# A change to a kernel

A Trainium2 kernel in raw Bass. Each change is traced through the code before it is run; then its result is given, and at the end why.

## The inputs

From the reference program:

~~~python
D_MODEL = 1024
BATCH = 1
SEQ = 256
DEPTH = 2
GRID_W = 64
CTX_LEN = 256
EPS = 1e-6
N_HEADS = 8
HEAD_DIM = 64
V_DIM = 2 * HEAD_DIM
QK_W = N_HEADS * 2 * HEAD_DIM
ATTN_W = N_HEADS * V_DIM
ROPE_HALF = HEAD_DIM // 2
ROPE_BASE = 10000.0
Q_BLOCK = 128
POOL_SIZES = (2, 4, 8, 16)
N_POOL_GROUPS = 4
POOL_W = D_MODEL
POOL_G = POOL_W // N_POOL_GROUPS
CONV_W = D_MODEL
CONV_K = 3
N_BRANCH = 3
N_MOD = 6
N_KEYS = 128
N_EXPERTS = N_KEYS * N_KEYS
PEER_HEADS = 8
PEER_TOPK = 16
PEER_QDIM = 256
PEER_HALF = PEER_QDIM // 2
PEER_CHUNK = 128
Q_OFF = 0
K_OFF = Q_OFF + QK_W
V_OFF = K_OFF + QK_W
POOL_OFF = V_OFF + ATTN_W
CIN_OFF = POOL_OFF + POOL_W
CB_OFF = CIN_OFF + CONV_W
CC_OFF = CB_OFF + CONV_W
GATE_OFF = CC_OFF + CONV_W
IN_W = GATE_OFF + N_BRANCH * D_MODEL
PLE_DIM = 256
MIX_WIDTH = D_MODEL
RET_HEAD_DIM = 128
RET_HEADS = (MIX_WIDTH // 2) // RET_HEAD_DIM
RET_WIDTH = RET_HEADS * RET_HEAD_DIM
MOBA_HEAD_DIM = 128
MOBA_WIDTH = MOBA_HEADS * MOBA_HEAD_DIM
def setup_inputs(seed=0):
    out = dict(first_inputs(seed))
    for name, value in second_inputs(seed + 1).items():
        if name != "x":
            out[name + "_2"] = value
    return out
def setup_inputs(seed=0):
    import zlib
    import numpy as np
    out = dict(_drawn_inputs(seed))
    spreads = {}
    factors = {'q_norm_g': 5.734,
     'k_norm_g': 5.631,
     'lam_vecs': 2.861,
     'attn_norm_g': 4.069,
     'pool_scale': 3.441,
     'norm_g_2': 2.954,
     'ret_norm_g_2': 6.261,
     'q_norm_g_2': 8.0,
     'k_norm_g_2': 8.0,
     'ple_norm_g_2': 15.82}
    for name, (base, spread) in spreads.items():
        noise = np.random.default_rng([zlib.crc32(name.encode()), seed]).standard_normal(out[name].shape)
        drawn = base * np.exp(spread * noise) if base else spread * noise
        out[name] = __import__('jax').numpy.asarray(drawn.astype(out[name].dtype))
    for name, factor in factors.items():
        out[name] = (out[name] * factor).astype(out[name].dtype)
    return out
~~~

## The kernel

This version passes the check below. Parts that the changes do not touch are left out, as marked.

~~~python
import math
from contextlib import ExitStack
import numpy as np
import concourse.bass as bass
from concourse import mybir
F32 = mybir.dt.float32
U32 = mybir.dt.uint32
ALU = mybir.AluOpType
ACT = mybir.ActivationFunctionType
AX_X = mybir.AxisListType.X
P = 128
BANK = 512
D = 1024
KC = D // P
SEQ = 256
NT = 2
N_HEADS, HEAD_DIM = 8, 64
GRID_W = 64
EPS = 1e-6
# ... lines 20 to 31 left out
class Counts:
# ... lines 33 to 37 left out
    def at(self, key):
# ... lines 39 to 42 left out
    def inc(self, ins, *key):
        self.n += self.step
        ins.then_inc(self.sem, self.step)
        if key:
            self.counts.put(key, self.n)
        return self.n
class Lane:
# ... lines 50 to 55 left out
    def inc(self, ins, *key):
        self.last = self.ops.inc(ins, *key)
# ... lines 58 to 61 left out
    def wait_ge(self, of, *key):
        signal = of.ops if isinstance(of, Lane) else of
        self.until(signal, signal.counts.at(key))
# ... lines 65 to 69 left out
    def mark(self, *key):
        self.ops.counts.put(key, max(self.ops.n, 1))
# ... lines 72 to 86 left out
class Kernel:
    def __init__(self, nc, ctx, counts, dram):
# ... lines 89 to 95 left out
        self.sp = Lane("sp", nc.sync, signal("sp_ops", 1))
# ... lines 97 to 101 left out
        self.bmod_in = signal("b_mod_landed", 16)
# ... lines 103 to 121 left out
        self.xT = sb("xT", KC, BANK)
        self.w = [sb(f"w{s}", KC * BANK) for s in range(2)]
        self.big = sb("big", 4, 4 * D)
        self.merged = sb("merged", 4, D)
# ... lines 126 to 128 left out
        self.ident = sb("ident", P)
        self.rope = sb("rope", 2, 4, 32)
        self.small = sb("small", 640)
        self.tmp2 = sb("tmp2", 4, BANK)
        self.mrow = sb("mrow", BANK)
        self.smallu = sb("smallu", 96, dt=U32)
        self.ps = ctx.enter_context(nc.psum_tensor("ps", [P, 8, BANK], F32))
# ... lines 136 to 141 stand in the diff
        return self.big[:, tile, 3 * D:4 * D]
    def end(self, lane, stage):
        lane.mark("end", stage, lane.name)
    def after(self, lane, stage):
        for e in self.engines:
            lane.wait_ge(e, "end", stage, e.name)
# ... lines 148 to 150 left out
        for dst, src in parts[:-1]:
# ... lines 152 to 159 left out
    def linear_sp(self, sp, name, chunks, source, kc=KC, last=0):
        for c in range(chunks):
            self.load_w(sp, c % 2, [(self.wk(c % 2, kc), source(c))], (name, "mm", c, last), name, c)
    def linear_pe(self, pe, name, lhs, tiles, chunks, out, kc=KC, rows=P, flip=0):
# ... lines 164 to 174 left out
    def transposed_pe(self, pe, name, src, n_tiles, banks=8):
        for tile in range(n_tiles):
            for half in range(2):
                i = 2 * tile + half
                if i >= banks:
                    pe.wait_ge(self.act, name, "turned", i - banks)
                for j in range(4):
                    ins = pe.e.transpose(self.ps[:, i % banks, j * P:(j + 1) * P], src(tile)[:, (4 * half + j) * P:(4 * half + j + 1) * P],
                                         self.ident[:, :])
                pe.inc(ins, name, "turn", i)
    def transposed_act(self, act, name, n_tiles, dst, banks=8):
        for i in range(2 * n_tiles):
            act.wait_ge(self.pe, name, "turn", i)
            tile, k0 = i // 2, 4 * (i % 2)
            act.inc(act.e.copy(dst[:, k0:k0 + 4, tile * P:(tile + 1) * P],
                               self.ps[:, i % banks, :].rearrange("p (k t) -> p k t", k=4)), name, "turned", i)
    def norm_sp(self, sp, name, slots, g_row, mods):
        self.load_row(sp, slots[0], g_row, name, 0)
        if mods is not None:
            self.load_row(sp, slots[1], mods(1), name, 1)
            self.load_row(sp, slots[2], mods(0), name, 2)
    def norm_act(self, act, name, tiles):
        junk = self.tmp[:, 0:2, :].rearrange("p a b -> p (a b)")
        for i, tile in enumerate(tiles):
            act.inc(act.x.activation(junk, self.h[:, tile, :], ACT.Square, accum_out=self.small[:, 8 + i:9 + i]))
        act.mark(name, "squares")
    def norm_pool(self, pool, name, n, col=8):
        s = self.small[:, col:col + n]
        pool.wait_ge(self.dve, name, "mean")
        pool.inc(pool.e.tensor_tensor(s, s, self.minus_half.broadcast_to((P, n)), ALU.pow), name, "rstd")
    def norm_dve(self, dve, name, tiles, dst, slots, modulated):
        n = len(tiles)
        gain = None
        if slots is not None:
            gain, shift = self.bc[:, slots[0], :], self.bc[:, slots[2], :]
            dve.wait_ge(self.row_in[slots[0]], "row", name, 0)
        if modulated:
            dve.wait_ge(self.row_in[slots[1]], "row", name, 1)
            dve.wait_ge(self.row_in[slots[2]], "row", name, 2)
            dve.inc(dve.x.scalar_tensor_tensor(out=gain, in0=self.bc[:, slots[1], :], scalar=1.0, in1=gain, op0=ALU.add, op1=ALU.mult))
        s = self.small[:, 8:8 + n]
        dve.wait_ge(self.act, name, "squares")
        dve.inc(dve.x.tensor_scalar(s, s, 1.0 / D, EPS, ALU.mult, ALU.add), name, "mean")
        dve.wait_ge(self.pool, name, "rstd")
        for i, tile in enumerate(tiles):
            rstd = self.small[:, 8 + i:9 + i]
            if gain is None:
                dve.inc(dve.x.tensor_scalar(dst(i), self.h[:, tile, :], rstd, None, ALU.mult))
                continue
            dve.inc(dve.x.scalar_tensor_tensor(out=dst(i), in0=self.h[:, tile, :], scalar=rstd, in1=gain, op0=ALU.mult, op1=ALU.mult))
            if modulated:
                dve.inc(dve.x.tensor_tensor(dst(i), dst(i), shift, ALU.add))
        dve.mark(name, "normed")
# ... lines 228 to 231 left out
        for dst, src in [(self.rope[:, :, :, :], d["rope"]), (self.small[:, 312:316], d["mask"]),
                         (self.h[:, 0:2, :], d["x"].rearrange("b (t p) d -> p (b t) d", p=P))]:
# ... lines 234 to 243 left out
        g = (12 * l + c) % 3
        return g, slice(32 + 32 * g, 34 + 32 * g)
# ... lines 246 to 251 stand in the diff
            self.load_w(sp, c % 2, [(self.wk(c % 2), self.columns("w_mod", l, c))], ("mod", l, c), "mod", l, c)
    def mods_stored(self, sp, l, rows):
        for r in rows:
            for c in (2 * r, 2 * r + 1):
                sp.wait_ge(self.mods_out[self.mod_place(l, c)[0]], "mods", l, c)
    def mods_pe(self, pe, l, chunks, bank=7):
        cT = self.small[:, 32:48]
        for c in chunks:
            n, (g, at) = 12 * l + c, self.mod_place(l, c)
            pe.wait_ge(self.w_in[c % 2], "w", "mod", l, c)
            if n >= 3:
                pe.wait_ge(self.act, "mod copied", n - 3)
            for k in range(KC):
# ... lines 265 to 279 stand in the diff
    def mod_dve(self, dve):
        cT, sg = self.small[:, 32:48], self.small[:, 64:80]
        dve.wait_ge(self.act, "c tanh")
        dve.inc(dve.x.tensor_scalar(sg, sg, 0.5, 0.5, ALU.mult, ALU.add))
# ... lines 284 to 288 left out
    def norm_rope_dve(self, dve, l, tile, scratch):
# ... lines 290 to 293 left out
        dve.wait_ge(self.gain_in, "qk gain", l)
# ... lines 295 to 297 left out
        dve.wait_ge(self.pool, "rope", l, tile, "rstd")
# ... lines 299 to 302 left out
    def k_norm_dve(self, dve, l, tile, scratch):
# ... lines 304 to 309 left out
        dve.wait_ge(self.pool, "rope", l, tile, "rstd")
# ... lines 311 to 317 left out
    def norm_rope_pool(self, pool, l, tile):
        n = 32 if tile < 2 else 16
        ss = self.small[:, 256:256 + n]
        pool.wait_ge(self.dve, "rope", l, tile, "mean")
# ... lines 322 to 341 left out
    def project_act(self, act, name, tiles, first, chunks, flip=0):
        nb = len(tiles)
        for c in range(chunks):
            for i, tile in enumerate(tiles):
                at = (first(tile) + c) * BANK
# ... lines 347 to 451 left out
    def gated_dve(self, dve, l, branch, tiles, product, first, scale_row=None, beside=None):
        name, n = ("gated", l, branch), len(tiles)
        for c in range(2):
            cols = slice(c * BANK, (c + 1) * BANK)
            for i, tile in enumerate(tiles):
# ... lines 457 to 461 left out
                src = self.big[:, tile, cols]
                if product:
                    src = self.ps[:, 4 + i, :]
# ... lines 465 to 472 left out
    def pool_sp(self, sp, l, project):
        band = self.bc[:, 4:6, :].rearrange("p a (w t) -> p a w t", w=4)
        self.band_in.inc(sp.e.dma_start(band, self.d["band"]), "band", l)
        self.load_row(sp, 3, self.d["pool_scale"][l:l + 1, :], "pool scale", l)
        if project:
            self.linear_sp(sp, f"pool{l}", 2, lambda c: self.w_cols(l, POOL_OFF + c * BANK), last=1)
        self.gated_sp(sp, l, 1, "pool")
    def pool_pe(self, pe, l, streams, project):
        tiles = list(range(2 * streams))
# ... lines 482 to 495 left out
        tiles = list(range(2 * streams))
# ... lines 497 to 507 left out
    def pool_dve(self, dve, l, streams):
        dve.wait_ge(self.row_in[3], "row", "pool scale", l)
# ... lines 510 to 525 left out
    def att_pe(self, pe, l):
        units = self.att_units()
        nu = len(units)
        bank = lambda n: 2 * ((n + 2) % 4)
        for pair in range(N_HEADS // 2):
# ... lines 531 to 535 left out
            for s in range(2):
                first = pair * 256 + s * P
                bank_free(2 * s)
                for i in range(2):
                    for tl in range(4 if i else 2):
                        src = self.k_at(tl) if i else self.big[:, tl, 0:D]
                        ins = pe.e.transpose(self.ps[:, 2 * s + i, tl * P:(tl + 1) * P], src[:, first:first + P], self.ident[:, :])
                    pe.inc(ins, *key, "turn", s, i)
            def scores(n):
                s, q = units[n]
                b = bank(n)
                pe.wait_ge(self.act, *key, "turned", s, 1)
                if b < 4:
                    pe.wait_ge(self.act, *key, "turned", b // 2, 1)
# ... lines 550 to 579 left out
    def att_act(self, act, l):
        units = self.att_units()
        nu = len(units)
        bank = lambda n: 2 * ((n + 2) % 4)
        scale = HEAD_DIM ** -0.5
# ... lines 585 to 587 left out
        for pair in range(N_HEADS // 2):
# ... lines 589 to 594 left out
            def exponentials(n):
# ... lines 596 to 601 left out
                for i in range(2):
                    act.inc(act.e.activation(st["e"][:, i, :], self.ps[:, b + i, :], ACT.Exp, bias=st["m"][:, i:i + 1],
                                             scale=scale, accum_out=st["m"][:, 2 + i:3 + i]))
# ... lines 605 to 621 left out
    def att_dve(self, dve, l):
        units = self.att_units()
        nu = len(units)
        bank = lambda n: 2 * ((n + 2) % 4)
        scale = HEAD_DIM ** -0.5
# ... lines 627 to 659 left out
    def att_norm_dve(self, dve, l):
# ... lines 661 to 663 left out
        dve.wait_ge(self.gain_in, "attn gain", l)
# ... lines 665 to 668 left out
        for tile in range(n):
# ... lines 670 to 672 left out
            dve.inc(dve.x.tensor_scalar(ss, ss, 1.0 / P, EPS, ALU.mult, ALU.add), "att norm", l, tile, "mean")
            dve.wait_ge(self.pool, "att norm", l, tile, "rstd")
            dve.inc(dve.x.tensor_tensor(o, o, ss.unsqueeze(2).broadcast_to((P, 8, P)), ALU.mult))
            dve.inc(dve.x.tensor_tensor(o, o, g.unsqueeze(1).broadcast_to((P, 8, P)), ALU.mult))
    def att_norm_pool(self, pool, l):
        ss = self.small[:, 256:264]
        for tile in range(2):
            pool.wait_ge(self.dve, "att norm", l, tile, "mean")
            pool.inc(pool.e.tensor_tensor(ss, ss, self.minus_half.broadcast_to((P, 8)), ALU.pow), "att norm", l, tile, "rstd")
    def residual_sp(self, sp, name, weight, l, last):
        self.linear_sp(sp, name, 2, lambda c: self.columns(weight, l, c), last=last)
    def residual_dve(self, dve, name, tiles, gate_rows):
        nb = len(tiles)
        for c in range(2):
            cols = slice(c * BANK, (c + 1) * BANK)
            for i, tile in enumerate(tiles):
                hh, bank = self.h[:, tile, cols], self.ps[:, c * nb + i, :]
                dve.wait_ge(self.pe, name, "mm", c, i)
                if gate_rows is None:
                    dve.inc(dve.x.tensor_tensor(hh, hh, bank, ALU.add), name, "out", c, i)
                    continue
                t = self.tmp[:, tile % 2, :]
                dve.inc(dve.x.tensor_tensor(t, bank, gate_rows(tile)[:, cols], ALU.mult), name, "out", c, i)
                dve.inc(dve.x.tensor_tensor(hh, hh, t, ALU.add))
# ... lines 697 to 718 stand in the diff
    def mix_sp(self, sp, l):
        self.after(sp, ("att", l))
        self.mods_stored(sp, l, range(2, 6))
        self.load_row(sp, 0, self.mod_row(l, 0)(2), "gate2", l, 0)
        self.norm_sp(sp, f"norm2{l}0", (3, 4, 5), self.d["norm2_g"][l:l + 1, :], self.mod_row(l, 0, 3))
        self.gated_sp(sp, l, 0, None)
        self.residual_sp(sp, f"mix{l}", "w_out", l, 1)
# ... lines 726 to 751 stand in the diff
        self.end(pe, ("att", 0))
        self.mix_pe(pe, 0, [0, 1])
    def mix_pe(self, pe, l, tiles):
# ... lines 755 to 758 left out
        self.transposed_pe(pe, f"mT{l}", lambda t: self.merged[:, t, :], len(tiles))
        pe.wait_ge(self.act, f"mT{l}", "turned", 2 * len(tiles) - 1)
        self.linear_pe(pe, f"mix{l}", self.lhs, tiles, 2, self.dve)
# ... lines 762 to 787 stand in the diff
        self.end(act, ("att", 0))
        self.mix_act(act, 0, [0, 1])
    def mix_act(self, act, l, tiles):
        self.after(act, ("att", l))
        act.wait_ge(self.dve, "att normed", l)
# ... lines 793 to 795 left out
        self.transposed_act(act, f"mT{l}", len(tiles), self.xT)
# ... lines 797 to 804 stand in the diff
        self.gated_dve(dve, 0, 2, [0, 1], "conv", True)
        self.end(dve, "convolved0")
        self.after(dve, "convolved0")
# ... lines 808 to 813 left out
    def mix_dve(self, dve, l, tiles):
        self.att_norm_dve(dve, l)
        dve.mark("att normed", l)
        self.gated_dve(dve, l, 0, tiles, None, False)
        self.end(dve, f"attended{l}")
        dve.wait_ge(self.row_in[0], "row", "gate2", l, 0)
# ... lines 820 to 827 stand in the diff
        self.end(pool, "pooled0")
        self.end(pool, ("att", 0))
        self.att_norm_pool(pool, 0)
        self.end(pool, "attended0")
# ... lines 832 to 838 stand in the diff
        convT = self.bb[:, :].rearrange("p (k t) -> p k t", k=KC)[:, :, 0:SEQ]
# ... lines 840 to 846 left out
        self.pool_sp(sp, 1, False)
        self.after(sp, "pooled1")
        self.att_sp(sp, 1)
        self.mix_sp(sp, 1)
# ... lines 851 to 859 stand in the diff
        pe.wait_ge(self.act, "kv1", "out", 3, 1)
# ... lines 861 to 870 left out
    def layer1_act(self, act):
        self.after(act, "peer01")
# ... lines 873 to 879 stand in the diff
        self.end(act, "convolved1")
# ... lines 881 to 885 left out
        self.end(act, ("att", 1))
# ... lines 887 to 893 stand in the diff
        dve.wait_ge(self.act, "kv1", "out", 3, 1)
# ... lines 895 to 914 left out
    def aheadT(self):
        return self.merged[:, 2:4, :].rearrange("p a b -> p (a b)").rearrange("p (k t) -> p k t", k=KC)
    def ahead_w(self):
# ... lines 918 to 940 stand in the diff
        self.norm_pool(pool, "norm10", 2)
# ... lines 942 to 944 left out
        for turn in range(KC):
# ... lines 946 to 951 left out
    def ahead_pe(self, pe):
        xT, place = self.aheadT(), self.ahead_place()
        proj_w, conv_w = self.ahead_w()
        for turn in range(KC):
# ... lines 956 to 967 left out
            for n, g in enumerate((2, 0, 1)):
                if n == 1:
                    pe.wait_ge(self.act, "ahead", "copied", turn)
# ... lines 971 to 975 left out
    def ahead_act(self, act):
        place = self.ahead_place()
        for turn in range(KC):
# ... lines 979 to 986 left out
            act.wait_ge(act, "ahead", "copied", turn)
            dst = self.d["ahead"].rearrange("t p n -> p t n")[:, :, turn * BANK:(turn + 1) * BANK]
# ... lines 989 to 1001 left out
        for turn in range(KC):
# ... lines 1003 to 1015 left out
    def side_plan(self, name, stages, first, last):
        total = sum(time for _, time, _ in stages)
        plan, at, n = {"emptied": []}, first, 0
        for stage, time, by in stages:
# ... lines 1020 to 1022 left out
            at, n = at + length, n + len(by)
        self.plans[name] = plan
    def slot(self, name, stage, share, lag=0):
        at, length, _ = self.plans[name][stage]
# ... lines 1027 to 1038 left out
    def side_linear_sp(self, sp, name, stage, chunks, source, slots=(0, 1)):
# ... lines 1040 to 1056 left out
    def side_copied_act(self, act, name, stage, chunks, dst, n_all=None):
# ... lines 1058 to 1073 left out
    def side_gated_pe(self, pe, name, stage, product, lhs, turned, ready=None):
# ... lines 1075 to 1110 left out
    def side_gated_act(self, act, name, stage, product, sg, free):
        parts = 2 if product else 1
        for c in range(2):
            for i in range(2):
# ... lines 1115 to 1117 left out
                if c:
                    act.wait_ge(self.dve, name, stage, "merged", c - 1, i)
# ... lines 1120 to 1123 left out
    def side_gated_dve(self, dve, name, stage, product, sg, merged, src, first, scale_row=None):
# ... lines 1125 to 1201 left out
    def ctx_views(self):
# ... lines 1203 to 1206 left out
        turned = lambda a: a.rearrange("p (k t) -> p k t", k=KC)
        units = [w1[:, 1024 + 1024 * u:2048 + 1024 * u] for u in range(2)]
        return dict(early=turned(early), q=lambda i: early[:, i * D:(i + 1) * D], k=lambda i: self.big[:, 2 + i, 2 * D:3 * D],
                    v=lambda i: self.big[:, 2 + i, 3 * D:4 * D], xT=turned(self.tmp2[:, :, :].rearrange("p a b -> p (a b)")),
                    merged=[self.merged[:, 2 + i, :] for i in range(2)], sg=[tmp[:, i * BANK:(i + 1) * BANK] for i in range(2)],
# ... lines 1212 to 1216 left out
                    gain=self.small[:, 512:576], ss=self.small[:, 256:288], att_gain=self.small[:, 128:256])
# ... lines 1218 to 1224 left out
    def ctx_sp(self, sp):
# ... lines 1226 to 1235 left out
        sp.wait_ge(self.dve, name, "gate0", "merged", 1, 1)
        self.band_in.inc(sp.e.dma_start(v["band"], self.d["band"]), "ctx band")
        self.side_gated_sp(sp, name, 0, "gate1", 1, "pool")
        sp.wait_ge(self.dve, name, "gate1", "merged", 1, 1)
        self.load_row(sp, 5, self.mod_row(0, 1)(2), "ctx gate2")
        self.side_linear_sp(sp, name, "mix", 2, lambda c: self.columns("w_out", 0, c))
    def ctx_pe(self, pe):
# ... lines 1243 to 1245 left out
        pe.wait_ge(self.act, "ctx xT")
# ... lines 1247 to 1257 left out
        for n in range(4):
            yield self.slot(name, "turn", n / 4)
            if n == 0:
                pe.wait_ge(self.dve, name, "gate1", "merged", 1, 1)
# ... lines 1262 to 1294 left out
    def ctx_dve(self, dve):
# ... lines 1296 to 1302 left out
        dve.wait_ge(self.row_in[5], "row", "ctx pool scale")
# ... lines 1304 to 1314 left out
    def ctx_pool(self, pool):
        name, v = "ctx", self.ctx_views()
        yield self.slot(name, "att", 0.02, 5)
        pool.wait_ge(self.dve, name, "q mean")
        pool.inc(pool.e.tensor_tensor(v["ss"], v["ss"], self.minus_half.broadcast_to((P, 32)), ALU.pow), name, "q rstd")
        yield self.slot(name, "gate0", 0.02, 10)
        pool.wait_ge(self.dve, name, "o mean")
        pool.inc(pool.e.tensor_tensor(v["ss"][:, 0:16], v["ss"][:, 0:16], self.minus_half.broadcast_to((P, 16)), ALU.pow), name, "o rstd")
    def ctx_q_norm_dve(self, dve):
# ... lines 1324 to 1333 left out
        for n in range(4):
            yield self.slot(name, "att", 0.1, 3)
            dve.wait_ge(self.gain_in, "ctx q gain")
            dve.wait_ge(self.pool, name, "q rstd")
            dve.inc(dve.x.tensor_tensor(q(n), q(n), v["ss"][:, 8 * n:8 * n + 8].unsqueeze(2).broadcast_to((P, 8, 64)), ALU.mult))
            dve.inc(dve.x.tensor_tensor(q(n), q(n), v["gain"].unsqueeze(1).broadcast_to((P, 8, 64)), ALU.mult))
# ... lines 1340 to 1389 left out
    def ctx_att_act(self, act):
        name, v = "ctx", self.ctx_views()
        bank = lambda u: self.side_bank(name, "att", 3 * (u // 2) + 1 + u % 2)
# ... lines 1393 to 1397 left out
        for u in range(16):
# ... lines 1399 to 1406 left out
            for a in range(2):
                act.inc(act.e.activation(v["e"][i][:, a, :], self.ps[:, bank(u), a * SEQ:(a + 1) * SEQ], ACT.Exp, bias=v["m"][i][:, a:a + 1],
                                         scale=HEAD_DIM ** -0.5, accum_out=v["m"][i][:, 2 + a:3 + a]))
# ... lines 1410 to 1418 left out
    def ctx_att_dve(self, dve):
        name, v = "ctx", self.ctx_views()
        scale, lam = HEAD_DIM ** -0.5, self.small[:, 80:84]
# ... lines 1422 to 1448 left out
    def peer_views(self):
# ... lines 1450 to 1453 left out
        v = dict(cand=flat[:, 0:256], cand2=flat[:, 256:512], hot=flat[:, 512:1024].rearrange("p (i k j) -> p i k j", i=2, k=TOPK),
# ... lines 1455 to 1463 left out
                 xT=self.tmp2[:, :, :].rearrange("p a b -> p (a b)").rearrange("p (k t) -> p k t", k=KC),
# ... lines 1465 to 1534 left out
        for at, (kind, e) in enumerate(self.peer_order()):
# ... lines 1536 to 1569 left out
        for at, (kind, e) in enumerate(self.peer_order()):
# ... lines 1571 to 1633 left out
        dve.inc(dve.x.scalar_tensor_tensor(out=g2, in0=g2, scalar=1.0, in1=x, op0=ALU.add, op1=ALU.mult), name, "weights", part)
# ... lines 1635 to 1654 left out
    def peer_dve(self, dve, l, stream, ahead=False):
        name, p = f"peer{l}{stream}", self.peer_views()
        dve.wait_ge(self.pe, f"{name} xT", "turn", 3)
# ... lines 1658 to 1663 left out
        for at, (kind, e) in enumerate(self.peer_order()):
# ... lines 1665 to 1673 left out
            if k == 0:
                if step % 2:
                    dve.wait_ge(self.pe, name, "experts turned", part)
# ... lines 1677 to 1698 left out
        for at, (kind, e) in enumerate(order):
# ... lines 1700 to 1718 left out
    def bias_sp(self, sp):
# ... lines 1720 to 1726 left out
        turned = self.merged[:, 2:4, :]
        for qt in range(2):
            src = bass.AP(self.d["line"].tensor, SEQ - (qt + 1) * P, [[1, P], [BANK, 4], [1, SEQ]])
# ... lines 1730 to 1742 left out
        self.bias = self.big[:, 2, 2048:4096]
# ... lines 1744 to 1752 left out
    def second_setup_act(self, act):
        self.after(act, "peer10")
        b4 = self.bias.rearrange("p (h q k) -> p h q k", h=4, q=2)
        for qt in range(2):
            for a in range(2):
                act.wait_ge(self.pe, "bias mm", qt, a)
                act.inc(act.e.copy(b4[:, 2 * a:2 * a + 2, qt, :], self.ps[:, 2 * qt + a, :].rearrange("p (h k) -> p h k", h=2)), "bias", qt, a)
    def second_setup_pool(self, pool):
        b4 = self.bias.rearrange("p (h q k) -> p h q k", h=4, q=2)
        for qt in range(2):
            pool.wait_ge(self.act, "bias", qt, 1)
# ... lines 1764 to 1766 left out
        part, turn, s = c // 4, (c % 4) // 2, c % 2
# ... lines 1768 to 1787 left out
    def second_pe(self, pe, i):
# ... lines 1789 to 1791 left out
        pe.wait_ge(self.dve, f"norm2nd{i}", "normed")
        self.transposed_pe(pe, f"x2T{i}", mixed, 2)
        pe.wait_ge(self.act, f"x2T{i}", "turned", 3)
# ... lines 1795 to 1802 left out
        pe.wait_ge(self.act, f"m2T{i}", "turned", 3)
        self.linear_pe(pe, f"out2{i}", self.lhs, [0, 1], 2, self.dve)
        pe.wait_ge(self.dve, f"norm ple{i}", "normed")
        self.transposed_pe(pe, f"g2T{i}", mixed, 2)
        pe.wait_ge(self.act, f"g2T{i}", "turned", 3)
# ... lines 1808 to 1852 left out
    def second_dve(self, dve, i):
# ... lines 1854 to 1861 left out
        dve.wait_ge(self.gain_in, "qk gain 2", i)
        dve.wait_ge(self.tables_in, "tables 2")
        dve.wait_ge(self.act, f"in2{i}", "out", 3, 1)
        for t in range(2):
# ... lines 1866 to 1869 left out
            dve.inc(dve.x.tensor_scalar(ss, ss, 1.0 / P, EPS, ALU.mult, ALU.add), "qk 2", i, t, "mean")
            dve.wait_ge(self.pool, "qk 2", i, t, "rstd")
# ... lines 1872 to 1887 left out
        mean = [self.small[:, 392 + 4 * t:396 + 4 * t] for t in range(2)]
        sq = [self.tmp[:, t, :].rearrange("p (s d) -> p s d", d=P) for t in range(2)]
        dve.wait_ge(self.row_in[4], "row", "ret gain", i)
        for t in range(2):
# ... lines 1892 to 1894 left out
            dve.wait_ge(self.act, "centred squares", i, t)
            dve.inc(dve.x.reduce_sum(ss[:, 4 * t:4 * t + 4], sq[t], AX_X))
        dve.inc(dve.x.tensor_scalar(ss, ss, 1.0 / P, EPS, ALU.mult, ALU.add), "ret norm", i, "mean")
        dve.wait_ge(self.pool, "ret norm", i, "rstd")
# ... lines 1899 to 1908 left out
        dve.wait_ge(self.row_in[3], "row", "ple gain", i)
        s = self.small[:, 8:10]
        dve.wait_ge(self.act, "ple squares", i)
        dve.inc(dve.x.tensor_scalar(s, s, 1.0 / D, EPS, ALU.mult, ALU.add), "ple norm", i, "mean")
        dve.inc(dve.x.tensor_scalar(gate, gate, 0.5, 0.5, ALU.mult, ALU.add))
        dve.wait_ge(self.pool, "ple norm", i, "rstd")
# ... lines 1915 to 1920 left out
    def power_pool(self, pool, s, n, *key):
        pool.wait_ge(self.dve, *key, "mean")
        pool.inc(pool.e.tensor_tensor(s, s, self.minus_half.broadcast_to((P, n)), ALU.pow), *key, "rstd")
# ... lines 1924 to 1945 left out
    def heads2_pe(self, pe, i):
        for pair in range(RET_HEADS // 2):
# ... lines 1948 to 1957 left out
            for s in range(2):
                T = self.w[s][:, 1024:2048].rearrange("p (b n) -> p b n", b=2)
                pe.wait_ge(self.act, *key, "turned", s, 1)
# ... lines 1961 to 1987 left out
    def heads2_act(self, act, i):
        for pair in range(RET_HEADS // 2):
            key = ("heads", i, pair)
            for s in range(2):
                T = self.w[s][:, 1024:2048].rearrange("p (b n) -> p b n", b=2)
# ... lines 1993 to 2011 left out
    def heads2_dve(self, dve, i):
        for pair in range(RET_HEADS // 2):
# ... lines 2014 to 2028 left out
            for s in range(2):
# ... lines 2030 to 2033 left out
                dve.inc(dve.x.tensor_tensor(sm3, sm3, mx[:, 4:6].unsqueeze(2).broadcast_to((P, 2, 256)), ALU.mult), *key, "a", s)
    def program_sp(self):
        sp = self.sp
# ... lines 2037 to 2043 stand in the diff
        self.peer_sp(sp, 0, 1, self.mod_row(0, 1))
# ... lines 2045 to 2047 left out
        self.peer_sp(sp, 1, 0, self.mod_row(1, 0))
# ... lines 2049 to 2051 left out
        self.stored.inc(sp.e.dma_start(self.d["out"].rearrange("b (t p) d -> p (b t) d", p=P), self.h[:, 0:2, :]), "out")
        sp.wait_ge(self.stored, "out")
# ... lines 2054 to 2060 stand in the diff
        self.ahead_prep_pe(pe)
        self.after(pe, "ahead ready")
# ... lines 2063 to 2069 left out
        pe.wait_ge(self.act, "bias", 1, 1)
        self.second_pe(pe, 0)
        self.second_pe(pe, 1)
    def program_act(self):
        act = self.act
        self.mod_act(act)
# ... lines 2076 to 2082 stand in the diff
        self.after(act, "ahead ready")
        self.norm_act(act, "norm201", [2, 3])
# ... lines 2085 to 2184 left out
def host_arrays(inputs):
# ... lines 2186 to 2191 left out
    w = np.asarray(inputs["w_in"])[:, :, CIN_OFF:GATE_OFF].reshape(L, KC, P, 3, KC, P).transpose(0, 4, 2, 1, 3, 5)
    a["w_conv"] = np.ascontiguousarray(w).reshape(L, KC, P, 3 * D)
    w = np.asarray(inputs["pool_w"]).reshape(L, 4, 2, P, 256).transpose(0, 3, 1, 2, 4)
    a["pool_w"] = np.ascontiguousarray(w).reshape(L, P, 8 * 256)
# ... lines 2196 to 2201 stand in the diff
    a["u"] = np.ascontiguousarray(inputs["peer_u"]).reshape(L * N_EXPERTS, D)
    a["v"] = np.ascontiguousarray(inputs["peer_v"]).reshape(L * N_EXPERTS, D)
    a["pT"] = np.ascontiguousarray(np.asarray(inputs["p_2"])[:, 0].transpose(0, 2, 1))
    a.update(tables())
    return a
def program(nc, arrays, known):
    dram = {n: nc.dram_tensor(f"in_{n}", a.shape, mybir.dt.from_np(a.dtype), kind="ExternalInput").ap() for n, a in arrays.items()}
    dram["mods"] = nc.dram_tensor("mods", (2, 2, 6 * D), F32).ap()
    dram["ahead"] = nc.dram_tensor("ahead", (NT, P, 4 * D), F32).ap()
    dram["ahead_conv"] = nc.dram_tensor("ahead_conv", (KC, P, SEQ), F32).ap()
    dram["line"] = nc.dram_tensor("line", (4, BANK), F32).ap()
# ... lines 2213 to 2227 left out
~~~

## The check

Each version is built for the chip and then run in the instruction-level simulator with its race detector on. The run must end, and the outputs must be finite and agree with the reference within bounds. A version can fail by a data race, a semaphore race, a deadlock, NaN or inf, wrong values, a read of memory that it has not written, or a refusal by the build. The simulator fills memory that was never written with NaN and refuses most reads of bytes that still belong to an earlier tile.

## Change 1, to the kernel above

~~~diff
--- before.py
+++ after.py
@@ -136,6 +136,7 @@
         self.minus_half = self.small[:, 0:1]
         self.root_2_pi = self.small[:, 1:2]
         self.iota = self.small[:, 48:64]
+        self.mcol = self.small[:, 320:384]
     def side_lanes(self):
         return [e.beside() for e in (self.pe, self.act, self.dve, self.pool, self.sp)]
     def ba(self, tile):
@@ -246,6 +247,7 @@
     def mods_start_sp(self, sp):
         self.c_in.inc(sp.e.dma_start(self.small[:, 32:48].rearrange("p (k s) -> p k s", s=2), self.d["c_cols"]), "c")
         self.bmod_in.inc(sp.e.dma_start(self.ident[:, :], self.d["ident"]))
+        self.bmod_in.inc(sp.e.dma_start(self.small[:, 416:432], self.d["norm1_cols"]))
         self.bmod_in.inc(sp.e.dma_start(self.mrow[0:24, :], self.d["b_mod"].rearrange("l (c n) -> (l c) n", n=BANK)), "b_mod")
     def mods_sp(self, sp, l, chunks):
         for c in chunks:
@@ -265,15 +267,64 @@
                 pe.e.matmul(self.ps[at, bank, :], cT[:, 2 * k:2 * k + 2], self.wk(c % 2)[:, k, :], start=k == 0, stop=False)
             ins = pe.e.matmul(self.ps[at, bank, :], self.ident[0:24, n:n + 1].broadcast_to((24, 2)), self.mrow[0:24, :], start=False, stop=True)
             pe.inc(ins, "mod", l, c)
+            if c < 4:
+                pe.wait_ge(self.act, "mod copied", n)
+                if c:
+                    pe.wait_ge(self.act, "mod column", l, c - 1)
+                for j in range(4):
+                    ins = pe.e.matmul(self.ps[:, 6, 2 * j:2 * j + 2], self.mrow[at, j * P:(j + 1) * P], self.ident[at, at], start=True, stop=True)
+                pe.inc(ins, "mod turned", l, c)
     def mods_act(self, act, l, chunks, bank=7):
         for c in chunks:
             n, (g, at) = 12 * l + c, self.mod_place(l, c)
             act.wait_ge(self.pe, "mod", l, c)
             if n >= 3:
                 act.wait_ge(self.mods_out[g], "mods", (n - 3) // 12, (n - 3) % 12)
+                if (n - 3) % 12 < 4:
+                    act.wait_ge(self.pe, "mod turned", (n - 3) // 12, (n - 3) % 12)
             act.inc(act.e.copy(self.mrow[at, :], self.ps[at, bank, :]), "mod copied", n)
             act.wait_ge(act, "mod copied", n)
             self.mods_out[g].inc(act.e.dma_start(self.d["mods"][l][:, c * BANK:(c + 1) * BANK], self.mrow[at, :]), "mods", l, c)
+            if c < 4:
+                act.wait_ge(self.pe, "mod turned", l, c)
+                act.inc(act.e.copy(self.mcol[:, 32 * l + 8 * c:32 * l + 8 * c + 8], self.ps[:, 6, 0:8]), "mod column", l, c)
+    def mod_columns_dve(self, dve, l):
+        scale = self.mcol[:, 32 * l + 16:32 * l + 32].rearrange("p (k s) -> p k s", s=2)
+        gain = self.small[:, 416 + 8 * l:424 + 8 * l].unsqueeze(2).broadcast_to((P, KC, 2))
+        dve.wait_ge(self.bmod_in, "b_mod")
+        dve.wait_ge(self.act, "mod column", l, 3)
+        dve.inc(dve.x.scalar_tensor_tensor(out=scale, in0=scale, scalar=1.0, in1=gain, op0=ALU.add, op1=ALU.mult), "mod gain", l)
+    def rstd_dve(self, dve, name, tiles, dst):
+        n = len(tiles)
+        s = self.small[:, 8:8 + n]
+        dve.wait_ge(self.act, name, "squares")
+        dve.inc(dve.x.tensor_scalar(s, s, 1.0 / D, EPS, ALU.mult, ALU.add), name, "mean")
+        dve.wait_ge(self.pool, name, "rstd")
+        for i, tile in enumerate(tiles):
+            dve.inc(dve.x.tensor_scalar(dst(i), self.h[:, tile, :], self.small[:, 8 + i:9 + i], None, ALU.mult), name, "scaled", i)
+    def modulated_pe(self, pe, name, src, n):
+        for k in range(KC):
+            for t in range(n):
+                if not k:
+                    pe.wait_ge(self.dve, name, "scaled", t)
+                ins = pe.e.transpose(self.ps[:, k, t * P:(t + 1) * P], src(t)[:, k * P:(k + 1) * P], self.ident[:, :])
+            pe.inc(ins, name, "turn", k)
+    def modulated(self, lane, name, l, streams, dst):
+        for k in range(lane is self.dve, KC, 2):
+            lane.wait_ge(self.pe, name, "turn", k)
+            lane.wait_ge(self.dve, "mod gain", l)
+            for i, s in enumerate(streams):
+                at = 32 * l + 2 * k + s
+                shift, gain = self.mcol[:, at:at + 1], self.mcol[:, at + 16:at + 17]
+                out, src = dst[:, k, i * SEQ:(i + 1) * SEQ], self.ps[:, k, i * SEQ:(i + 1) * SEQ]
+                if lane is self.act:
+                    lane.inc(lane.e.activation(out, src, ACT.Identity, scale=gain, bias=shift))
+                else:
+                    lane.inc(lane.e.tensor_scalar(out, src, gain, shift, ALU.mult, ALU.add))
+        lane.mark(name, "modulated", lane.name)
+    def modulated_ready(self, pe, name):
+        pe.wait_ge(self.act, name, "modulated", "act")
+        pe.wait_ge(self.dve, name, "modulated", "dve")
     def mod_act(self, act):
         act.wait_ge(self.c_in, "c")
         act.inc(act.e.activation(self.small[:, 64:80], self.small[:, 32:48], ACT.Tanh, scale=0.5), "c tanh")
@@ -697,22 +748,18 @@
     def mod_row(self, l, s, base=0):
         return lambda i: self.d["mods"][l, s:s + 1, (base + i) * D:(base + i + 1) * D]
     def layer0_sp(self, sp):
-        self.mods_stored(sp, 0, (0, 1))
-        for s in range(2):
-            self.norm_sp(sp, f"norm0{s}", range(3 * s, 3 * s + 3), self.d["norm1_g"][0:1, :], self.mod_row(0, s))
-        self.mods_sp(sp, 0, range(4, 8))
         self.linear_sp(sp, "q0", 2, lambda c: self.w_cols(0, c * BANK), last=1)
         self.linear_sp(sp, "kv0", 4, lambda c: self.w_cols(0, (2 + c) * BANK), last=3)
         self.norm_rope_sp(sp, 0)
-        self.mods_sp(sp, 0, (8, 9))
+        self.mods_sp(sp, 0, (4, 5))
         self.conv_sp(sp, 0)
-        self.mods_sp(sp, 0, (10,))
+        self.mods_sp(sp, 0, (6, 7))
         self.gated_sp(sp, 0, 2, "conv")
+        self.mods_sp(sp, 0, (8, 9, 10))
+        self.after(sp, "convolved0")
+        self.pool_sp(sp, 0, True)
         self.mods_sp(sp, 0, (11,))
         self.mods_sp(sp, 1, (0,))
-        self.after(sp, "convolved0")
-        self.pool_sp(sp, 0, True)
-        self.mods_sp(sp, 1, (1,))
         self.after(sp, "pooled0")
         self.att_sp(sp, 0)
         self.mix_sp(sp, 0)
@@ -726,26 +773,25 @@
     def layer0_pe(self, pe):
         pe.wait_ge(self.bmod_in, "b_mod")
         pe.wait_ge(self.dve, "c silu")
-        self.mods_pe(pe, 0, range(8))
-        pe.wait_ge(self.dve, "norm01", "normed")
-        pe.wait_ge(self.act, "mod copied", 7)
-        self.transposed_pe(pe, "xT0", self.ba, 4)
-        pe.wait_ge(self.act, "xT0", "turned", 7)
+        self.mods_pe(pe, 0, range(4))
+        pe.wait_ge(self.act, "mod column", 0, 3)
+        self.modulated_pe(pe, "norm0", self.ba, 4)
+        self.modulated_ready(pe, "norm0")
         self.linear_pe(pe, "q0", self.lhs, [0, 1], 2, self.act)
         pe.wait_ge(self.act, "q0", "out", 1, 1)
         self.linear_pe(pe, "kv0", self.lhs, [0, 1, 2, 3], 4, self.act, flip=1)
         pe.wait_ge(self.act, "kv0", "out", 3, 3)
-        self.mods_pe(pe, 0, (8, 9))
+        self.mods_pe(pe, 0, (4, 5))
         self.conv_pe(pe, 0, SEQ)
-        self.mods_pe(pe, 0, (10,))
+        self.mods_pe(pe, 0, (6, 7))
         pe.wait_ge(self.dve, "conv", 0, "out", KC - 1)
         self.gated_pe(pe, 0, 2, [0, 1], "conv")
-        self.mods_pe(pe, 0, (11,))
-        self.mods_pe(pe, 1, (0,))
+        self.mods_pe(pe, 0, (8, 9, 10))
         self.end(pe, "convolved0")
         self.after(pe, "convolved0")
         self.pool_pe(pe, 0, 1, True)
-        self.mods_pe(pe, 1, (1,))
+        self.mods_pe(pe, 0, (11,))
+        self.mods_pe(pe, 1, (0,))
         self.end(pe, "pooled0")
         self.after(pe, "pooled0")
         self.att_pe(pe, 0)
@@ -762,26 +808,24 @@
         self.end(pe, f"mixed{l}")
     def layer0_act(self, act):
         act.wait_ge(self.start_in, "start")
-        self.norm_act(act, "norm00", [0, 1])
-        self.mods_act(act, 0, range(6))
-        act.wait_ge(self.dve, "norm00", "normed")
-        self.norm_act(act, "norm01", [2, 3])
-        self.mods_act(act, 0, (6, 7))
-        self.transposed_act(act, "xT0", 4, self.xT)
+        self.norm_act(act, "norm0", [0, 1, 2, 3])
+        self.mods_act(act, 0, range(4))
+        self.modulated(act, "norm0", 0, (0, 1), self.xT)
         self.project_act(act, "q0", [0, 1], lambda tile: 0, 2)
+        act.wait_ge(self.dve, "norm0", "modulated", "dve")
         act.inc(act.x.copy(self.ctx_views()["early"], self.xT[:, :, SEQ:2 * SEQ]))
         self.project_act(act, "kv0", [0, 1, 2, 3], self.kv_chunk, 4, flip=1)
-        self.mods_act(act, 0, (8, 9))
+        self.mods_act(act, 0, (4, 5))
         self.conv_act(act, 0, SEQ)
-        self.mods_act(act, 0, (10,))
+        self.mods_act(act, 0, (6, 7))
         act.wait_ge(self.dve, "rope done", 0)
         self.gated_act(act, 0, 2, [0, 1], "conv")
-        self.mods_act(act, 0, (11,))
-        self.mods_act(act, 1, (0,))
+        self.mods_act(act, 0, (8, 9, 10))
         self.end(act, "convolved0")
         self.after(act, "convolved0")
         self.pool_act(act, 0, 1, True)
-        self.mods_act(act, 1, (1,))
+        self.mods_act(act, 0, (11,))
+        self.mods_act(act, 1, (0,))
         self.end(act, "pooled0")
         self.after(act, "pooled0")
         self.att_act(act, 0)
@@ -797,8 +841,9 @@
         self.end(act, f"mixed{l}")
     def layer0_dve(self, dve):
         dve.wait_ge(self.start_in, "start")
-        self.norm_dve(dve, "norm00", [0, 1], lambda i: self.ba(i), range(0, 3), True)
-        self.norm_dve(dve, "norm01", [2, 3], lambda i: self.ba(2 + i), range(3, 6), True)
+        self.rstd_dve(dve, "norm0", [0, 1, 2, 3], self.ba)
+        self.mod_columns_dve(dve, 0)
+        self.modulated(dve, "norm0", 0, (0, 1), self.xT)
         dve.wait_ge(self.act, "kv0", "out", 3, 3)
         self.conv_dve(dve, 0, 1)
         dve.mark("rope done", 0)
@@ -820,8 +865,7 @@
         self.residual_dve(dve, f"mix{l}", tiles, lambda tile: self.bc[:, 0, :])
         self.end(dve, f"mixed{l}")
     def layer0_pool(self, pool):
-        self.norm_pool(pool, "norm00", 2)
-        self.norm_pool(pool, "norm01", 2)
+        self.norm_pool(pool, "norm0", 4)
         for tile in range(4):
             self.norm_rope_pool(pool, 0, tile)
         self.end(pool, "convolved0")
@@ -832,7 +876,6 @@
         self.end(pool, "mixed0")
     def layer1_sp(self, sp):
         self.after(sp, "peer01")
-        self.norm_sp(sp, "norm11", range(3, 6), self.d["norm1_g"][1:2, :], self.mod_row(1, 1))
         self.mods_sp(sp, 1, range(4, 10))
         sp.wait_ge(self.proj_out, "ahead proj", 7)
         self.ahead_in.inc(sp.e.dma_start(self.big[:, 0:2, :], self.d["ahead"].rearrange("t p n -> p t n")), "ahead in")
@@ -851,9 +894,9 @@
     def layer1_pe(self, pe):
         self.after(pe, "peer01")
         self.mods_pe(pe, 1, range(4, 10))
-        pe.wait_ge(self.dve, "norm11", "normed")
-        self.transposed_pe(pe, "xT1", lambda i: self.ba(2 + i), 2)
-        pe.wait_ge(self.act, "xT1", "turned", 3)
+        pe.wait_ge(self.act, "mod copied", 21)
+        self.modulated_pe(pe, "norm11", lambda i: self.ba(2 + i), 2)
+        self.modulated_ready(pe, "norm11")
         self.linear_pe(pe, "kv1", self.lhs, [2, 3], 4, self.act)
         self.mods_pe(pe, 1, (10, 11))
         pe.wait_ge(self.tables_in, "conv in")
@@ -873,7 +916,7 @@
         act.inc(act.e.copy(self.xT[:, :, 0:SEQ], self.aheadT()))
         self.norm_act(act, "norm11", [2, 3])
         self.mods_act(act, 1, range(4, 10))
-        self.transposed_act(act, "xT1", 2, self.xT[:, :, SEQ:2 * SEQ])
+        self.modulated(act, "norm11", 1, (1,), self.xT[:, :, SEQ:2 * SEQ])
         self.project_act(act, "kv1", [2, 3], self.kv_chunk, 4)
         self.mods_act(act, 1, (10, 11))
         self.gated_act(act, 1, 2, [0, 1], "conv")
@@ -887,7 +930,8 @@
         self.mix_act(act, 1, [0, 1])
     def layer1_dve(self, dve):
         self.after(dve, "peer01")
-        self.norm_dve(dve, "norm11", [2, 3], lambda i: self.ba(2 + i), range(3, 6), True)
+        self.rstd_dve(dve, "norm11", [2, 3], lambda i: self.ba(2 + i))
+        self.modulated(dve, "norm11", 1, (1,), self.xT[:, :, SEQ:2 * SEQ])
         dve.wait_ge(self.ahead_in, "ahead in")
         for tile in range(2):
             self.heads_norm_dve(dve, 1, tile, self.tmp2)
@@ -918,23 +962,22 @@
         return self.wk(0), self.w[1][:, 0:3 * D].rearrange("p (k g n) -> p k g n", k=KC, g=3)
     def ahead_prep_sp(self, sp):
         self.after(sp, "peer00")
-        self.mods_stored(sp, 1, (0, 1))
-        self.norm_sp(sp, "norm10", (0, 1, 2), self.d["norm1_g"][1:2, :], self.mod_row(1, 0))
         self.norm_sp(sp, "norm201", (3, 4, 5), self.d["norm2_g"][0:1, :], self.mod_row(0, 1, 3))
         self.taps_in.inc(sp.e.dma_start(self.small[:, 288:312].rearrange("p (k t) -> p k t", t=3), self.d["conv_w"][1]), "taps", 1)
     def ahead_prep_pe(self, pe):
         self.after(pe, "peer00")
-        pe.wait_ge(self.dve, "norm10", "normed")
-        self.transposed_pe(pe, "aheadT", lambda i: self.merged[:, i, :], 2)
+        self.modulated_pe(pe, "norm10", lambda i: self.merged[:, i, :], 2)
         self.end(pe, "ahead ready")
     def ahead_prep_act(self, act):
         self.after(act, "peer00")
         self.norm_act(act, "norm10", [0, 1])
-        self.transposed_act(act, "aheadT", 2, self.aheadT())
+        self.modulated(act, "norm10", 1, (0,), self.aheadT())
         self.end(act, "ahead ready")
     def ahead_prep_dve(self, dve):
         self.after(dve, "peer00")
-        self.norm_dve(dve, "norm10", [0, 1], lambda i: self.merged[:, i, :], (0, 1, 2), True)
+        self.mod_columns_dve(dve, 1)
+        self.rstd_dve(dve, "norm10", [0, 1], lambda i: self.merged[:, i, :])
+        self.modulated(dve, "norm10", 1, (0,), self.aheadT())
         dve.wait_ge(self.taps_in, "taps", 1)
         self.end(dve, "ahead ready")
     def ahead_prep_pool(self, pool):
@@ -2037,7 +2080,7 @@
         self.start_sp(sp)
         self.mods_sp(sp, 0, (2, 3))
         self.layer0_sp(sp)
-        self.mods_sp(sp, 1, (2, 3))
+        self.mods_sp(sp, 1, (1, 2, 3))
         self.peer_sp(sp, 0, 0, self.mod_row(0, 0))
         self.ctx_sp(sp)
         self.ahead_prep_sp(sp)
@@ -2054,7 +2097,7 @@
     def program_pe(self):
         pe = self.pe
         self.layer0_pe(pe)
-        self.mods_pe(pe, 1, (2, 3))
+        self.mods_pe(pe, 1, (1, 2, 3))
         self.after(pe, "mixed0")
         together(self.peer_pe(pe, 0, 0), [(0, 1, self.ctx_pe(pe.beside()))])
         self.end(pe, "peer00")
@@ -2076,7 +2119,7 @@
         self.layer0_act(act)
         self.after(act, "mixed0")
         self.norm_act(act, "norm200", [0, 1])
-        self.mods_act(act, 1, (2, 3))
+        self.mods_act(act, 1, (1, 2, 3))
         together(self.peer_act(act, 0, 0), [(0, 1, self.ctx_act(act.beside()))])
         self.end(act, "peer00")
         self.ahead_prep_act(act)
@@ -2196,6 +2239,7 @@
     a["lam_vecs"] = np.ascontiguousarray(inputs["lam_vecs"]).reshape(L, -1)
     c = np.stack([np.asarray(inputs["c"])[0], np.asarray(inputs["c_ctx"])])
     a["c_cols"] = np.ascontiguousarray(c.reshape(2, KC, P).transpose(2, 1, 0))
+    a["norm1_cols"] = np.ascontiguousarray(np.asarray(a["norm1_g"]).reshape(2 * KC, P).T)
     a["conv_w"] = np.ascontiguousarray(np.asarray(inputs["conv_w"]).reshape(L, 3, KC, P).transpose(0, 3, 2, 1))
     keys = np.asarray(inputs["peer_keys"]).reshape(L, 2 * PEER_HEADS, N_KEYS, P)
     a["keysT"] = np.ascontiguousarray(keys.transpose(0, 3, 1, 2)).reshape(L, P, -1)
~~~

### Trace

1. The diff, hunk by hunk.
   - `mcol` names `small[:, 320:384]`.
   - A DMA brings `norm1_cols` into `small[:, 416:432]` on `bmod_in`.
   - `mods_pe` and `mods_act` gain a turn through PSUM bank 6 for c < 4, with keys "mod turned" and "mod column".
   - New helpers are `mod_columns_dve`, `rstd_dve`, `modulated_pe`, `modulated` and `modulated_ready`.
   - `layer0_*` replaces the norm00/norm01 pair with norm0 over four tiles, and moves the mod chunks.
   - `layer1_*` and `ahead_prep_*` use the new helpers for norm11 and norm10.
   - `program_*` runs layer 1 chunks (1, 2, 3) after layer 0. `host_arrays` adds `norm1_cols`.

2. `bmod_in` now receives three DMAs, 48 in all, and "b_mod" is put at the last one. Could a wait pass early? The only printed waits ask for "b_mod", the full 48, so no partial mix of engine completions satisfies them. The DVE also waits for it before reading columns 416:432. The host array is [16,128] transposed to [128,16], and column 8l+k holds norm1_g[l, kP+p], which matches `416 + 8*l`.

3. Bank 6 turn, c=0, l=0: n=0, g=0, rows 32:34. The operands are `mrow[32:34, jP:(j+1)P]` and `ident[32:34, 32:34]`, both with K=2 starting at partition 32. The output is [128,2] at columns 2j:2j+2. c=1 uses partition 64, c=2 uses 96, c=3 uses 32 again. The Trainium skill's TensorE page admits row tile starts 0/32/64/96, so these are legal. The diagonal block is a 2×2 identity, so column 2j+s is row s. Each of the four matmuls has start=True and clears only written bits. None accumulates later, so the data stands.

4. Different row tiles write bank 6 for c=0, 1 and 2. Can they meet? Before c=1, `pe.wait_ge(self.act, "mod column", l, c - 1)` requires ACT to have read c=0, which itself required "mod turned". The same holds at c=2 and c=3.

5. Deadlock over the turn: PE signals "mod" c and waits for "mod copied" n. ACT copies, issues the store, then waits for "mod turned". PE turns and signals. ACT copies to `mcol`. The loop advances. At n=3 ACT must overwrite rows 32:34; it waits for the store of n=0 and for "mod turned" (0,0). For n=12 the predecessor is c=9, which has no turn, and the code skips it. For n=15 it is (1,0), turned in the pool stage.

6. Layout in `mcol`: chunk c fills 32l+8c to 32l+8c+7. Chunks 0 and 1 are shift (k 0..7, two streams), chunks 2 and 3 are scale at +16. `at = 32*l + 2*k + s` reads the shift and `at + 16` the gain. For l=1, k=7, s=1 the gain is at 63, the last of 64 columns. The gain is (1+scale)*norm1_g, as in the old row form.

7. norm0 statistics: `norm_act` fills `small[:, 8:12]`, DVE scales n=4 after "squares", and pool raises four after "mean". `rstd_dve` waits for "rstd". Dropping norm01's old wait for norm00 is covered because the four columns are distinct.

8. PSUM at norm0: `modulated_pe` writes banks 0..7. Bank 7 last held n=3, whose copy is ahead of "mod column" (0,3) on ACT, and bank 6 was read by the "mod column" (0,3) copy. PE waits for (0,3). ACT drains even banks and DVE odd ones, each after "turn" k, so no bank has two readers. `modulated_ready` waits for both lanes before q0 reads `xT` or overwrites banks. The `early` copy on ACT needs DVE's half, and `act.wait_ge(self.dve, "norm0", "modulated", "dve")` supplies it.

9. Own-engine reads: DVE uses `lane.e.tensor_scalar` with pointer scalars it wrote in `mod_columns_dve`. The Trainium skill's VectorE page warns that the drain does not protect such a read; the loop's wait for "mod gain" on the DVE signal does. ACT's shift columns are its own writes, but "mod gain" follows "mod column" 3 by a cross-engine wait, so they are complete too.

10. Order of loads against consumers in layer 0. SP: 0..3, q0, kv0, 4,5, conv, 6,7, gated, 8,9,10, pool, 11, (1,0). PE and ACT have the same sequence. PE n=10 needs "mod copied" 7, which ACT does before gated. n=12 needs 9. No cycle appears. The body of `load_w` is left out, but each call passes its own consumer key. `mix_sp` still waits for rows 2..5, chunks 4..11, all issued before it.

11. Chunk (1,0) now writes bank 6 after `pool_pe`. Whether the pool gate holds bank 6 lies in left-out lines. ACT marks "pooled0" only after the column copy, so attention's bank 6 is safe.

12. Chunks (1,2,3) of layer 1: PE writes bank 6 before `after(pe, "mixed0")`. The mix residual uses banks c*2+i = 0..3, and its turns are 0..3, so bank 6 is not live there. Does the peer stage touch bank 6 before ACT's copy of (1,3)? Its "xT" turn counts to 3, four half-tiles, and later work depends on ACT after its mods; ctx waits for "ctx xT". The exact banks are left out, so nothing shows a conflict.

13. norm10: PE, ACT and DVE all start after "peer00". DVE turns `mcol` 1 after "mod column" (1,3), then scales into `merged[:, 0:2]`; the output goes to `merged[:, 2:4]`, which is disjoint. All ends precede "ahead ready". norm11: n=21 is chunk 9, the last copy of bank 7, and PE waits for it before reusing the bank. The output goes to the second half of `xT` while ACT's copy fills the first.

14. Lifetimes in `small`: printed uses are 256:288, 288:312, 312:316, 392:400 (second block only) and 512:576, none of which overlaps 320:384 or 416:432. Other users are left out.

15. Forecast: no printed line gives a fault. The riskiest new access is the bank 6 turn, closed by the "mod column" waits. The remaining risk is in left-out users of `small` and of bank 6. The change should pass.

Verdict before the run: it passes the check (chance of passing: 77 in 100).

### Result

The version passed the check. It also gave the right result on a Trainium2 chip.

## Why change 1 passed

A near version failed with a data race:

~~~text
RaceCondition: Single-core race (core 0)
READ(small) without proper synchronization with prior op WRITE(small) which is DVE instruction #11, but this READ is only synchronized with DVE instructions through #10.
Prior Instruction I-8993 : DVE TensorScalarPtr wait:S[dve_ops]>=10 out=[dt.float32@small_set+336:[[640, 128], [1, 16]]] in=[dt.float32@small_set+336:[[640, 128], [1, 16]], 1, dt.float32@small_set+416:[[640, 128], [1, 8], [0, 2]]] op0=AluOpType.add reverse0=False op1=AluOpType.mult reverse1=False apply_transpose=False is_tensor_scalar_addr=False is_scalar_tensor_tensor=True is_tensor_tensor_scan=False negate_second_output=False  update:S[dve_ops]++1
[cut]
~~~

From that version to this one (the hunks that bear on the fault; 7 others are left out):

~~~diff
--- before.py
+++ after.py
@@ -303,24 +303,19 @@
         for i, tile in enumerate(tiles):
             dve.inc(dve.x.tensor_scalar(dst(i), self.h[:, tile, :], self.small[:, 8 + i:9 + i], None, ALU.mult), name, "scaled", i)
-    def turned_place(self, k, n):
-        return (k, 0) if n == 4 else (k // 2, k % 2 * SEQ)
     def modulated_pe(self, pe, name, src, n):
         for k in range(KC):
-            bank, col = self.turned_place(k, n)
             for t in range(n):
                 if not k:
                     pe.wait_ge(self.dve, name, "scaled", t)
-                ins = pe.e.transpose(self.ps[:, bank, col + t * P:col + (t + 1) * P], src(t)[:, k * P:(k + 1) * P], self.ident[:, :])
+                ins = pe.e.transpose(self.ps[:, k, t * P:(t + 1) * P], src(t)[:, k * P:(k + 1) * P], self.ident[:, :])
             pe.inc(ins, name, "turn", k)
-    def modulated(self, lane, name, l, n, streams, dst):
+    def modulated(self, lane, name, l, streams, dst):
         for k in range(lane is self.dve, KC, 2):
-            bank, col = self.turned_place(k, n)
             lane.wait_ge(self.pe, name, "turn", k)
-            if lane is self.act:
-                lane.wait_ge(self.dve, "mod gain", l)
+            lane.wait_ge(self.dve, "mod gain", l)
             for i, s in enumerate(streams):
                 at = 32 * l + 2 * k + s
                 shift, gain = self.mcol[:, at:at + 1], self.mcol[:, at + 16:at + 17]
-                out, src = dst[:, k, i * SEQ:(i + 1) * SEQ], self.ps[:, bank, col + i * SEQ:col + (i + 1) * SEQ]
+                out, src = dst[:, k, i * SEQ:(i + 1) * SEQ], self.ps[:, k, i * SEQ:(i + 1) * SEQ]
                 if lane is self.act:
                     lane.inc(lane.e.activation(out, src, ACT.Identity, scale=gain, bias=shift))
~~~

The easiest place to break was the DVE reading, as a pointer scalar, a gain it has just written itself. In layer 0, `self.mod_columns_dve(dve, 0)` is followed directly by `self.modulated(dve, "norm0", ...)`. Its `lane.e.tensor_scalar(out, src, gain, shift, ...)` takes its gain from the `mcol` columns from offset 16 on, which that call has just written. The line that keeps this right is `lane.wait_ge(self.dve, "mod gain", l)`, run on both lanes.

The near version kept that wait under `if lane is self.act:`. Its message names the prior write I-8993, DVE instruction #11. That write goes to `small` from offset 336, 16 columns, with an input at 416. This is 320 + 16 and the `norm1_cols` columns, so it is the layer 0 gain from `mod_columns_dve`. The reader was synchronized only through #10. The cut message does not print the reader. It is likely the DVE lane's first `tensor_scalar`, since the ACT lane had the wait.

The deciding rule is in the message and in the Trainium skill's VectorE page. The automatic per-op drain does not order a same-engine read after a write, and a `[P,1]` scalar used by the very next op was measured stale. The passing version also gave the right result on a chip. The near version on a chip: not run.

The trace in hindsight. Step 9 decided it: it names the DVE's own pointer-scalar read and the "mod gain" wait.

Step 9 is false in "with pointer scalars it wrote in `mod_columns_dve`": the DVE wrote only the gain. The shift comes from ACT's "mod column" copy, ordered by the wait on "mod column" 3 before the gain is formed.

Step 14 is false in "printed uses are 256:288, 288:312, 312:316, 392:400 (second block only) and 512:576". Also printed are 0:2, 8:12, 32:48, 48:64, 64:80, 80:84 and 128:256. None of these overlaps 320:384 or 416:432.

Steps 10, 11, 12 and 14 rested partly on left-out lines. The pass leaves no reported conflict over bank 6 or `small`.

To carry over. When a change makes a DVE instruction take as pointer scalar a value that the DVE has just written, check that a wait that covers the write, or an explicit drain, stands between the two, above all where a wait is issued for only one of the lanes that share a helper.
